# A change to a kernel

A Trainium2 kernel in raw Bass. Each change is traced through the code before it is run; then its result is given, and at the end why.

## The inputs

From the reference program:

~~~python
D_MODEL = 1024
BATCH = 1
SEQ = 1024
DEPTH = 2
GRID_W = 64
CTX_LEN = 256
NORM_EPS = 1e-6
ROPE_BASE = 10000.0
Q_BLOCK = 128
MLA_HEADS = 6
MLA_Q_RANK = 256
MLA_KV_RANK = 128
MLA_NOPE = 64
MLA_ROPE = 32
MLA_V = 64
MLA_WIDTH = MLA_HEADS * MLA_V
MLA_SCALE = (MLA_NOPE + MLA_ROPE) ** -0.5
SWA_HEADS = 6
SWA_KV_HEADS = 2
SWA_REP = SWA_HEADS // SWA_KV_HEADS
SWA_HEAD_DIM = 64
SWA_WINDOW = 128
SWA_WIDTH = SWA_HEADS * SWA_HEAD_DIM
SWA_SCALE = SWA_HEAD_DIM ** -0.5
CONV_CH = 256
CONV_K = 3
MIX_WIDTH = MLA_WIDTH + SWA_WIDTH + CONV_CH
IN_SPLITS = (MLA_Q_RANK, MLA_KV_RANK, MLA_ROPE, SWA_WIDTH, SWA_KV_HEADS * SWA_HEAD_DIM, SWA_KV_HEADS * SWA_HEAD_DIM, CONV_CH, CONV_CH, CONV_CH)
IN_WIDTH = sum(IN_SPLITS)
N_EXPERTS = 16
EXPERT_FF = 512
EC_CAPACITY_FACTOR = 2
N_MOD = 6
DEPTH_2 = 1
CHUNK = 64
PLE_DIM = 256
ROPE_THETA = 10000.0
GLA_HEADS = 4
GLA_WIDTH = D_MODEL // 2
GLA_DK = GLA_WIDTH // 2 // GLA_HEADS
GLA_DV = GLA_WIDTH // GLA_HEADS
GLA_GATE_RANK = 16
def setup_inputs(seed=0):
    out = dict(first_inputs(seed))
    for name, value in second_inputs(seed + 1).items():
        if name != "x":
            out[name + "_2"] = value
    return out
def setup_inputs(seed=0):
    import zlib
    import numpy as np
    out = dict(_drawn_inputs(seed))
    spreads = {}
    factors = {'norm1_g': 4.116,
     'mla_q_norm_g': 8.0,
     'mla_kv_norm_g': 8.0,
     'swa_sink': 8.0,
     'norm2_g': 4.761,
     'b_a_2': 2.957,
     'lam_q2_2': 8.0,
     'lam_k2_2': 8.0,
     'norm_ple_2': 3.056}
    for name, (base, spread) in spreads.items():
        noise = np.random.default_rng([zlib.crc32(name.encode()), seed]).standard_normal(out[name].shape)
        drawn = base * np.exp(spread * noise) if base else spread * noise
        out[name] = __import__('jax').numpy.asarray(drawn.astype(out[name].dtype))
    for name, factor in factors.items():
        out[name] = (out[name] * factor).astype(out[name].dtype)
    return out
~~~

## The kernel

This version passes the check below. Parts that the changes do not touch are left out, as marked.

~~~python
from contextlib import ExitStack, contextmanager
import math
import numpy as np
import concourse.bass as bass
from concourse import mybir
F32 = mybir.dt.float32
F32R = mybir.dt.float32r
BF16 = mybir.dt.bfloat16
U32 = mybir.dt.uint32
I32 = mybir.dt.int32
ALU = mybir.AluOpType
ACT = mybir.ActivationFunctionType
AX = mybir.AxisListType
P = 128
D = 1024
KD = D // P
NCTX, NLAT = 256, 1024
NT = NCTX + NLAT
TT = NT // P
CT = NCTX // P
EPS = 1e-6
LAYERS = 2
NE, FF = 16, 512
CAP_L, CAP_C = 2 * NLAT // NE, 2 * NCTX // NE
SLOTS = CAP_L + CAP_C
# ... lines 26 to 30 left out
NTS = NT + 4
XT0 = 0
HT0 = XT0 + KD * NTS
# ... lines 34 to 40 left out
def flat(ap):
    return ap.rearrange("p a n -> p (a n)")
class Links:
    def __init__(self, eng, sem):
        self.eng, self.sem, self.n, self.base = eng, sem, 0, 0
# ... lines 46 to 58 left out
        self.psum = ctx.enter_context(nc.psum_tensor("psum", [P, 8 * 512], F32))
        self.bank = [self.psum[:, 512 * b:512 * (b + 1)] for b in range(8)]
# ... lines 61 to 65 left out
        self.ident = const("ident", [P, P])
        self.ones = const("ones", [P, P])
# ... lines 68 to 79 left out
    def at(self, off, *shape, dt=F32):
        n = math.prod(shape)
        assert off + n <= ARENA, (off, shape)
        for r0, r1 in ((XT0, HT0), (HT0, PR0), (PR0, ARENA)):
            if dt == F32 and r0 <= off and off + n <= r1:
                start, size = r0, r1 - r0
                break
        else:
            head = off % 8
            start, size = off - head, head + n
        key = (start, size, dt)
        if dt != F32 or key not in self.tensors:
            name = f"words{start}_{len(self.tensors)}"
            self.tensors[key if dt == F32 else name] = t = self.nc.alloc_sbuf_tensor_at(
                name, [P, size], dt, offset=self.arena_at + 4 * start)
        else:
            t = self.tensors[key]
        v = t[:, off - start:off - start + n]
        if len(shape) == 2:
            v = v.rearrange("p (a b) -> p a b", a=shape[0])
        if len(shape) == 3:
            v = v.rearrange("p (a b c) -> p a b c", a=shape[0], b=shape[1])
        return v
# ... lines 103 to 107 left out
        mine, before = self.pools[self.turn % 2], self.pools[(self.turn + 1) % 2]
# ... lines 109 to 121 left out
def linear(k, M, KT, chunks, w_tile, rhs, evac, engines, wide=P, wring=FREE0, before=None, more=None):
    C = len(chunks)
# ... lines 124 to 185 left out
def pick(T, m, t0, n, rows=slice(0, P)):
# ... lines 187 to 195 left out
    def __init__(self, k, l, sem, ring, rows, banks, columns, groups, slots=4):
# ... lines 197 to 208 left out
        for kt in range(KD):
# ... lines 210 to 227 left out
        link = Links(dve, self.own)
# ... lines 229 to 231 left out
        at = l * 6 * KD
# ... lines 233 to 306 left out
            dve.tensor_scalar(k.negsink[:, :], k.vec[:, k.v["sink"]:k.v["sink"] + 6 * LAYERS], -1.0, None, ALU.mult)
# ... lines 308 to 312 left out
class Norm:
    def __init__(self, k, sem, src, dst, KT, chunks, gain, shift, at_, width=D, each=False, parts=None,
                 parked=None, banks=range(8)):
# ... lines 316 to 347 left out
        for c, (t0, n, kts) in enumerate(work):
# ... lines 349 to 354 left out
        for c, (t0, n, kts) in enumerate(self.work if self.parts else []):
# ... lines 356 to 364 left out
    def sums(self, pe, c):
        if c < len(self.work):
            k, (t0, n, kts) = self.k, self.work[c]
            for s, kt in enumerate(kts, self.upto[c]):
                pe.wait_ge(self.squared, s + 1)
                pe.matmul(k.bank[self.banks[c]][:, 0:n], k.ones[:, :], self.sq[:, s % 4, 0:n],
                          start=(kt == kts[0]), stop=(kt == kts[-1])).then_inc(self.summed, 1)
# ... lines 372 to 376 left out
        link = Links(dve, self.own)
        for c, (t0, n, kts) in enumerate(self.work):
# ... lines 379 to 405 left out
        t0, n = self.chunks[c]
# ... lines 407 to 412 left out
        for c, (t0, n) in enumerate(self.chunks):
# ... lines 414 to 416 left out
        for c, (t0, n) in enumerate(self.chunks):
# ... lines 418 to 421 left out
        for c, (t0, n) in enumerate(self.chunks):
# ... lines 423 to 432 left out
class Scaled:
    EARLY = 5
    def __init__(self, k, sem, src, chunks, gain, parts, ring, r, banks, first=None, width=D, slots=8, place=lambda c, kt: KD * c + kt + 1):
        self.RING, self.place = slots, place
# ... lines 437 to 440 left out
        self.hi_set, self.lo_set, self.squared, self.paired, self.summed, self.meaned, self.rooted, self.r_set, self.own = [sem() for _ in range(9)]
    def his(self, act, c, kts):
        t0, n = self.chunks[c]
        for kt in kts:
            act.activation(self.parts[0](kt, t0, n), self.src(kt, t0, n), ACT.Copy, scale=self.gain(kt, t0)).then_inc(self.hi_set, 1)
    def los(self, dve, c, kts):
        t0, n = self.chunks[c]
        for kt in kts:
            dve.wait_ge(self.hi_set, self.place(c, kt))
            dve.scalar_tensor_tensor(self.parts[1](kt, t0, n), self.src(kt, t0, n), self.gain(kt, t0),
                                     self.parts[0](kt, t0, n).bitcast(F32), ALU.mult, ALU.subtract).then_inc(self.lo_set, 1)
    def squares(self, act, c):
        t0, n = self.chunks[c]
# ... lines 454 to 461 left out
        for c, (t0, n) in enumerate(self.chunks):
# ... lines 463 to 466 left out
    def sums(self, pe, c):
        t0, n = self.chunks[c]
        if self.banks[c] in self.banks[:c] and not self.first:
            pe.wait_ge(self.meaned, self.banks.index(self.banks[c]) + 1)
        for w in range(self.sums_of):
            for p in range(KD // 2):
                s = KD // 2 * (self.sums_of * c + w) + p
                pe.wait_ge(self.paired, s + 1)
                pe.matmul(self.k.bank[self.banks[self.sums_of * c + w]][:, 0:n], self.k.ones[:, :],
                          self.sq[:, 2 * s % self.RING, 0:n], start=(p == 0), stop=(p == KD // 2 - 1)).then_inc(self.summed, 1)
    def means(self, dve, c):
        t0, n = self.chunks[c]
        dve.wait_ge(self.summed, KD // 2 * self.sums_of * (c + 1))
        bank = lambda w: self.k.bank[self.banks[self.sums_of * c + w]][:, 0:n]
        link = self.link(dve)
# ... lines 482 to 488 left out
    def link(self, dve):
        if self.linked is None:
            self.linked = Links(dve, self.own)
        return self.linked
    def roots(self, act, c):
        t0, n = self.chunks[c]
# ... lines 495 to 498 left out
    def inverses(self, dve, c):
        t0, n = self.chunks[c]
        for w in reversed(range(self.sums_of)):
            r = (self.r[w] if self.first else self.r)[:, t0:t0 + n]
            dve.wait_ge(self.rooted, self.sums_of * c + self.sums_of - w)
            dve.reciprocal(r, r).then_inc(self.r_set, 1)
    def wait_r(self, eng, c):
        eng.wait_ge(self.r_set, self.sums_of * (c + 1))
def scaled_linear(k, M, w_tile, scaled, wring, whi, evict, act_work=None, dve_work=None, sync_work=None, pe_work=None):
    raw, lo, hi = k.at(wring, 2, D), k.part(wring, 2, D), k.part(whi, 2, D)
    with k.stage() as (block, sem):
        loaded, full, free = sem(2), sem(4), sem(4)
        w_hi, w_lo, sent = sem(), sem(), sem()
        S = scaled(sem)
        C = len(S.chunks)
# ... lines 514 to 569 left out
        def _(dve):
            def split(n):
                dve.wait_ge(w_hi, n + 1)
                dve.tensor_tensor(lo[:, n % 2, :], raw[:, n % 2, :], hi[:, n % 2, :].bitcast(F32), ALU.subtract).then_inc(w_lo, 1)
# ... lines 574 to 598 left out
def split_linear(k, M, KT, chunks, w_tile, x, evac, engines, wring, make=None, before=None, beside=None, whi=None, wide=P):
    C, W = len(chunks), KT * wide
    raw, lo = k.at(wring, 2, W), k.part(wring, 2, W)
    hi = k.part(wring + 2 * W if whi is None else whi, 2, W)
    with k.stage() as (block, sem):
# ... lines 604 to 668 left out
        def _(dve):
            def split(n):
                dve.wait_ge(w_hi, n + 1)
                dve.tensor_tensor(lo[:, n % 2, :], raw[:, n % 2, :], hi[:, n % 2, :].bitcast(F32), ALU.subtract).then_inc(w_lo, 1)
# ... lines 673 to 677 left out
TAB0 = SV0 + 2 * NT
def prepare(k, l, with_ctx):
    PR = k.at(PR0, 15, NT)
    MIX = k.at(HT0, KD, NT)
    SV = k.at(SV0, NT // P * 2, P)
    cos, sin = k.at(TAB0, NLAT), k.at(TAB0 + NLAT, NLAT)
    mcos, msin = k.at(TAB0 + 2 * NLAT, NLAT), k.at(TAB0 + 3 * NLAT, NLAT)
    swap, tmp = k.at(TAB0 + 4 * NLAT, P), k.at(TAB0 + 4 * NLAT + P, 2, 512)
    tmpm = k.at(TAB0 + 4 * NLAT + P + 1024, NLAT)
# ... lines 687 to 689 left out
    with k.stage() as (block, sem):
# ... lines 691 to 696 left out
        def _(pe):
# ... lines 698 to 702 left out
            for g in range(3):
                pe.wait_ge(used, g + 1)
                for t in range(4 * g, min(4 * g + 4, NT // P)):
                    mm = pe.transpose(k.bank[g][:, (t % 4) * P:(t % 4) * P + P], PR[:, SVT, t * P:(t + 1) * P], k.ident[:, :])
                mm.then_inc(tfull, 1)
        @block.scalar
        def _(act):
            for g in range(3):
                act.wait_ge(tfull, g + 1)
                n = min(4, NT // P - 4 * g)
                act.activation(SV[:, 8 * g:8 * g + 2 * n, 0:64], k.bank[g][:, 0:n * P].rearrange("p (a b) -> p a b", b=64), ACT.Copy)
        @block.gpsimd
        def _(pool):
            pool.memset(SV[:, :, 64:P], 1.0)
# ... lines 717 to 719 left out
            for f in range(2):
                pool.wait_ge(y, f + 1)
                t0 = seq[0][0]
                pool.tensor_tensor(MIX[:, 6 + f, t0:NT], PR[:, CU + f, t0:NT], PR[:, CB + f, t0:NT], ALU.mult)
# ... lines 724 to 744 left out
                    link(dve.tensor_scalar(yy[:, t0:t0 + ln], zz[:, t0:t0 + ln], taps(1, f), None, ALU.mult))
                    link(dve.scalar_tensor_tensor(yy[:, t0 + 1:t0 + ln], zz[:, t0:t0 + ln - 1], taps(0, f),
                                                  yy[:, t0 + 1:t0 + ln], ALU.mult, ALU.add))
                    ins = dve.scalar_tensor_tensor(yy[:, t0:t0 + ln - 1], zz[:, t0 + 1:t0 + ln], taps(2, f),
                                                   yy[:, t0:t0 + ln - 1], ALU.mult, ALU.add)
                    if n == len(seq) - 1:
                        ins.then_inc(y, 1)
def window_attention(k, l, with_ctx):
# ... lines 753 to 771 stand in the diff
    tokens = lambda kind, b: (NCTX if kind else 0) + P * b
    band = lambda b: list(range(max(b - 1, 0), min(b + 2, NB)))
# ... lines 774 to 782 stand in the diff
        def _(pe):
            def scores(u):
                kind, b, h = units[u]
                g, f, n = h % 2, h // 2, u // H
                if h == 0:
                    if n == 0:
                        pe.wait_ge(blank, 2)
                    pe.wait_ge(k_lo, 2 * piece(u))
                    pe.wait_ge(q_lo, 2 * n + 2)
# ... lines 792 to 796 left out
                if kind:
# ... lines 798 to 802 left out
                for c0, k0, n_, ts in todo:
                    hide = [(c0 + P * x, masks[y]) for x, y in enumerate(ts) if y in masks]
                    pe.matmul(S[:, c0:c0 + n_], q2, keys[:, g, k0:k0 + n_], start=True, stop=False, skip_group_check=True)
                    mm = pe.matmul(S[:, c0:c0 + n_], q2, klo[:, g, k0:k0 + n_], start=False, stop=not hide, skip_group_check=True)
                    for c1, mask in hide:
                        mm = pe.matmul(S[:, c1:c1 + P], idb, mask, start=False, stop=True, skip_group_check=True)
                mm.then_inc(s_full, 1)
            def turned(u):
                pe.wait_ge(p_set, u + 1)
                if u:
                    pe.wait_ge(pt_a, u)
                    pe.wait_ge(pt_b, second(u)) if second(u) else None
                for t in range(tiles(u)):
                    mm = pe.transpose(k.bank[4 + t // 4][:, (t % 4) * P:(t % 4 + 1) * P], pr[:, u % 2, t * P:(t + 1) * P], k.ident[:, :])
                    if t == min(4, tiles(u)) - 1 or t == 4:
# ... lines 818 to 836 stand in the diff
                turned(u)
# ... lines 838 to 843 stand in the diff
        def _(pool):
            for g in range(2):
                pool.memset(klo[half(1 - g), g, :].bitcast(F32), 0.0).then_inc(blank, 1)
        @block.scalar
        def _(act):
            def keys_of(n):
                t0, nt = pieces[n]
                for g in range(2):
                    for r in (g, 1 - g):
                        ins = act.activation(keys[half(r), g, t0:t0 + nt], PR[half(g), SK, t0:t0 + nt], ACT.Copy)
                    ins.then_inc(k_hi, 1)
            def queries(n):
                if n >= 2:
                    act.wait_ge(s_full, H * (n - 1))
                t0 = tokens(*blocks[n])
# ... lines 859 to 874 stand in the diff
            if len(pieces) > 1:
# ... lines 876 to 890 stand in the diff
            def keys_of(n):
                t0, nt = pieces[n]
                for g in range(2):
                    dve.wait_ge(k_hi, 2 * n + g + 1)
                    dve.tensor_tensor(klo[half(g), g, t0:t0 + nt], PR[half(g), SK, t0:t0 + nt], keys[half(g), g, t0:t0 + nt].bitcast(F32),
                                      ALU.subtract).then_inc(k_lo, 1)
            def queries(n):
                t0 = tokens(*blocks[n])
                for g in range(2):
                    dve.wait_ge(q_hi, 2 * n + g + 1)
                    dve.tensor_tensor(qs[g][half(1 - g), n % 2, :, :], PR[half(g), SQ:SQ + 3, t0:t0 + P],
                                      qs[g][half(g), n % 2, :, :].bitcast(F32), ALU.subtract).then_inc(q_lo, 1)
            def maxima(u):
                h = units[u][2]
                dve.wait_ge(s_full, u + 1)
# ... lines 906 to 924 stand in the diff
                keys_of(1)
            maxima(1)
            for u in range(N):
                if tiles(u) > 4:
                    dve.wait_ge(t_full, count_t(u) + 2)
                    if u >= 2:
                        dve.wait_ge(pv_done, u - 1)
# ... lines 932 to 942 stand in the diff
    PR = k.at(PR0, 15, NT)
    QT, KT, V = k.at(XT0, 6, NT), k.at(KT0, 6, NT), k.at(V0, NT // P * 6, P)
    o = V0 + 6 * NT
    wk, wq, wv = k.at(o, 3, P), k.at(o + 384, 6, 2, P), k.at(o + 1920, 384)
    table, tmp = k.at(o + 2304, NLAT), k.at(o + 2304 + NLAT, 3, 512)
    latents = [(NCTX, 512), (NCTX + 512, 512)]
    items = [("k", t, t0, n) for t in range(3) for t0, n in [(0, NCTX)] + latents]
    items += [("q", h, t0, n) for h in range(6) for t0, n in ([(0, NCTX)] if with_ctx else []) + latents]
    items += [("v", t, t * P, P) for t in range(NT // P)]
    rotated = [x for x, (kind, _, t0, _) in enumerate(items) if kind == "q" and t0 >= NCTX]
    takes = lambda eng, x: {"k": True, "q": eng == "act" or x in rotated, "v": (items[x][1] % 2 == 0) == (eng == "act")}[items[x][0]]
    upto = lambda eng, x: sum(takes(eng, y) for y in range(x + 1))
    with k.stage() as (block, sem):
# ... lines 956 to 964 left out
        def _(pe):
            for x, (kind, m, t0, n) in enumerate(items):
                bank = k.bank[x % 8]
                if kind != items[x - 1][0] or x == 0:
                    pe.wait_ge({"k": k_in, "q": q_in, "v": v_in}[kind], 16)
# ... lines 970 to 972 left out
                if kind == "k":
                    pe.matmul(bank[:, 0:n], wk[:, m, :], PR[:, CKV, t0:t0 + n], start=True, stop=True).then_inc(full, 1)
                elif kind == "q":
# ... lines 976 to 982 left out
        def _(act):
            for x, (kind, m, t0, n) in enumerate(items):
# ... lines 985 to 988 left out
                if kind == "k":
                    ins = act.activation(KT[0:64, 2 * m, t0:t0 + n], bank[0:64, 0:n], ACT.Copy)
                elif kind == "q":
# ... lines 992 to 1000 left out
        def _(dve):
            for x, (kind, m, t0, n) in enumerate(items):
# ... lines 1003 to 1006 left out
                if kind == "k":
                    dve.tensor_copy(KT[0:64, 2 * m + 1, t0:t0 + n], bank[64:P, 0:n]).then_inc(out["dve"], 1)
                elif kind == "q":
# ... lines 1010 to 1019 left out
        def _(pool):
            pool.memset(V[:, :, 64:P], 1.0).then_inc(ones_set, 1)
            pool.wait_ge(ones_set, 1)
            for y, x in enumerate(rotated):
                kind, m, t0, n = items[x]
# ... lines 1025 to 1027 left out
def latent_attention(k, l, with_ctx):
    QT, KT, V, MIX = k.at(XT0, 6, NT), k.at(KT0, 6, NT), k.at(V0, NT // P * 6, P), k.at(HT0, KD, NT)
    H, R, LAG, ROW = 6, 4, 2, MLA_ROW
# ... lines 1031 to 1033 left out
    pt, rec = k.at(o, R, 512), k.at(o + R * 512, 512)
    pm, mx = k.at(o + (R + 1) * 512, 3, 4, 4), k.at(o + (R + 1) * 512 + 48, 3, 4)
    one = k.at(o + (R + 1) * 512 + 64, NT)
    units = []
# ... lines 1038 to 1040 left out
    N = len(units)
# ... lines 1042 to 1044 left out
        h, t0, n, keys = units[u]
# ... lines 1046 to 1062 left out
    with k.stage() as (block, sem):
        hi_set, lo_act, lo_set, one_set, a_full, a_max, m_set, m_full, m_row = [sem() for _ in range(9)]
        c_full, p_set, d_done, rec_set, o_out, own = [sem() for _ in range(6)]
        @block.tensor
        def _(pe):
            def rough(p):
                u, q, c0, n = pieces[p]
# ... lines 1070 to 1095 left out
            def values(x):
                u, t = steps[x]
                h, t0, n, keys = units[u]
                if t == 0 and u >= 2:
                    pe.wait_ge(o_out, 2 * (u - 1))
# ... lines 1101 to 1119 left out
        def _(act):
# ... lines 1121 to 1135 left out
            for x in range(len(steps)):
# ... lines 1137 to 1141 left out
                act.activation(pt[:, x % R, 0:n], k.bank[C_BANK[x % 2]][:, 0:n], ACT.Exp, scale=MLA_SCALE).then_inc(p_set, 1)
# ... lines 1143 to 1147 left out
        def _(pool):
            pool.memset(one[ROW:ROW + 1, :], 1.0).then_inc(one_set, 1)
            pool.wait_ge(one_set, 1)
            for h in range(1, H):
# ... lines 1152 to 1155 left out
                pool.tensor_tensor(k_lo[0:96, h % 2, :], KT[0:96, h, :], k_hi[0:96, h % 2, :].bitcast(F32), ALU.subtract).then_inc(lo_set, 1)
                pool.tensor_tensor(q_lo[0:96, h % 2, first:NT], QT[0:96, h, first:NT], q_hi[0:96, h % 2, first:NT].bitcast(F32),
                                   ALU.subtract).then_inc(lo_set, 1)
        @block.vector
        def _(dve):
            link = Links(dve, own)
            def maximum(p):
                u, q, c0, n = pieces[p]
# ... lines 1164 to 1166 left out
                dve.reduce_max(pm[:, u % 3, q, c0 // 512:c0 // 512 + 1], k.bank[S_BANK[p % 3]][:, 0:n], AX.X).then_inc(a_max, 1)
# ... lines 1168 to 1174 left out
            def outputs(u, half):
                h, t0, n, keys = units[u]
                c = slice(half * n // 2, (half + 1) * n // 2)
                bank = k.bank[O_BANK[u % 2]]
                dve.wait_ge(d_done, begin[u + 1])
                dve.reciprocal(rec[0:64, c], bank[64:P, c]).then_inc(rec_set, 1)
                dve.wait_ge(rec_set, 2 * u + half + 1)
                dve.tensor_tensor(MIX[64 * (h % 2):64 * (h % 2) + 64, h // 2, t0 + c.start:t0 + c.stop], bank[0:64, c], rec[0:64, c],
                                  ALU.mult).then_inc(o_out, 1)
            first = 0 if with_ctx else NCTX
            dve.wait_ge(hi_set, 1)
            dve.tensor_tensor(k_lo[0:96, 0, :], KT[0:96, 0, :], k_hi[0:96, 0, :].bitcast(F32), ALU.subtract).then_inc(lo_set, 1)
            dve.wait_ge(hi_set, 2)
            dve.tensor_tensor(q_lo[0:96, 0, first:NT], QT[0:96, 0, first:NT], q_hi[0:96, 0, first:NT].bitcast(F32),
                              ALU.subtract).then_inc(lo_set, 1)
# ... lines 1190 to 1203 left out
def mixed(k, l, with_ctx):
    XT, MIX = k.at(XT0, KD, NT), k.at(HT0, KD, NT)
# ... lines 1206 to 1210 left out
    residual(k, KD, KD, chunks, lambda m: tile_of(k.a["w_o"][l], m), parts, lambda m, t0: mod(k, l, 2, m, t0), parked,
             make=lambda sem: Parts(k, sem, MIX, KD, chunks, parts), beside=rest if l == 0 else None)
# ... lines 1213 to 1216 left out
def residual(k, M, KT, chunks, w_tile, rhs, gate, before=None, wring=FREE0, make=None, put=None, beside=None):
    XT = k.at(XT0, KD, NT)
# ... lines 1219 to 1238 left out
        t0 = chunks[0][0]
# ... lines 1240 to 1242 left out
def project_in(k, l, with_ctx):
    X, PR, MIX = k.at(XN0, KD, NT), k.at(PR0, 15, NT), k.at(HT0, KD, NT)
# ... lines 1245 to 1247 left out
    SV = k.at(SV0, NT // P * 2, P)
# ... lines 1249 to 1251 left out
    tmp, zeros, bias = k.at(o + NT + 4 * D, NLAT), k.at(SEL0 - D, D), k.at(o + NT + 4 * D + NLAT, 15, 2)
# ... lines 1253 to 1260 left out
    M = len(order)
# ... lines 1262 to 1264 left out
    tokens = [0 if with_ctx or n < 4 else NCTX for n in range(M)]
    first = 0 if with_ctx else NCTX
    q_parts = [(0, NCTX), (NCTX, 512), (NCTX + 512, 512)] if with_ctx else [(NCTX, 512), (NCTX + 512, 512)]
    at = {m: n for n, m in enumerate(order)}
# ... lines 1269 to 1272 left out
    with k.stage() as (block, sem):
# ... lines 1274 to 1279 left out
        S = Scaled(k, sem, lambda kt, t0, n: X[:, kt, t0:t0 + n], ALL, gain, parts, PR0, r, (6, 7, 6), slots=16,
                   place=lambda c, kt: 2 * kt + c + 1 if c < 2 else 2 * KD + kt + 1)
# ... lines 1282 to 1297 left out
        def _(pe):
            def sums(n):
                if n in (KV_SUMS, KV_SUMS + 1):
                    pe.wait_ge(kv_sq, 1)
                    if n == KV_SUMS:
                        for c in (1, 2):
                            t0, nt = ALL[c]
                            pe.matmul(k.bank[5 + c][:, 0:nt], k.ones[:, :], square[:, t0:t0 + nt], start=True, stop=True).then_inc(kv_sum, 1)
                    else:
                        pe.wait_ge(kv_mean, 2)
                        pe.matmul(k.bank[6][:, 0:NCTX], k.ones[:, :], square[:, 0:NCTX], start=True, stop=True).then_inc(kv_sum, 1)
                if n == TURN:
                    pe.wait_ge(ready, at[SVT] + 1)
                    for g in range(3):
                        if g == 0:
                            pe.wait_ge(kv_mean, 3)
                        if g == 2:
                            pe.wait_ge(own_sv, 1)
                        for t in range(4 * g, min(4 * g + 4, NT // P)):
                            mm = pe.transpose(k.bank[6 + g % 2][:, (t % 4) * P:(t % 4) * P + P], PR[:, SVT, t * P:(t + 1) * P], k.ident[:, :])
                        mm.then_inc(turned, 1)
                if n in (Q_SUMS, Q_SUMS + 1):
                    pe.wait_ge(q_sq, 2)
                    for c, (t0, nt) in enumerate(q_parts):
                        if (c < 2) != (n == Q_SUMS):
                            continue
                        if c < 2:
                            pe.wait_ge(own_sv, 3)
                        else:
                            pe.wait_ge(q_mean, 1)
                        for f, q in enumerate((square, square2)):
                            mm = pe.matmul(k.bank[6 + c % 2][:, 0:nt], k.ones[:, :], q[:, t0:t0 + nt], start=(f == 0), stop=(f == 1))
                        mm.then_inc(q_sum, 1)
# ... lines 1331 to 1545 left out
    with_ctx = l < LAYERS - 1
# ... lines 1547 to 1555 left out
def route(k, l, with_ctx):
    X, Y = k.at(XT0, KD, NT), k.at(HT0, KD, NT)
# ... lines 1558 to 1571 left out
    tiles = list(range(0 if with_ctx else CT, NT // P))
# ... lines 1573 to 1578 left out
    SUM, AFF, BACK, LISTS = 3, 2, 2, (4, 5, 3)
    ROW = (7, 0, 1)
    with k.stage() as (block, sem):
        ld, flip_in, sq_set, wp_set, shb_set, sh_full, sh_out, summed, part_set, folded = [sem() for _ in range(10)]
        meaned, rooted, r_set, y_set, row_full, row_out, added, fold_set = [sem() for _ in range(8)]
        sent = sem(3)
        sub, ex, aff, afft, top, back, own, late, turned = [sem() for _ in range(9)]
# ... lines 1586 to 1603 left out
        def _(pe):
# ... lines 1605 to 1626 left out
            def fold_part(c):
                which, t0, nt = chunks[c]
                pe.wait_ge(part_set, c + 1)
                for x in range(nt // P):
                    t = t0 // P + x
                    mm = pe.matmul(k.bank[SUM][:, 32 * t:32 * t + 32], parts[:, c, x * P:(x + 1) * P], fold, start=True, stop=True,
                                   skip_group_check=True)
                return mm
            def affinities():
                pe.wait_ge(aff, 1)
                for t in tiles:
                    rr = ctx_rows if t < CT else half_rows[(t - CT) // 4]
                    c0 = (t if t < CT else (t - CT) % 4) * P
# ... lines 1640 to 1697 left out
            mm.then_inc(back, 1)
        @block.scalar
        def _(act):
# ... lines 1701 to 1703 left out
            def store(m):
                act.wait_ge(added, m + 1)
                act.dma_start(rowsv[tiles[m]], rows[m % 3]).then_inc(sent[m % 3], 16)
            def row(m):
                if m == 0:
                    act.wait_ge(r_set, 1)
# ... lines 1710 to 1731 left out
            act.activation(sm[:, t_first:, :], sm[:, t_first:, :], ACT.Exp).then_inc(ex, 1)
# ... lines 1733 to 1755 left out
        def _(dve):
# ... lines 1757 to 1765 left out
            for w in range(len(sets)):
                dve.tensor_copy(shb[:, w], k.mods[:, shift0:shift0 + KD, w:w + 1].to_broadcast([P, KD, P])).then_inc(shb_set, 1)
            link(dve.tensor_tensor(fold, k.ident[:, 0:32], k.ident[:, 32:64], ALU.add))
            link(dve.tensor_tensor(fold, fold, k.ident[:, 64:96], ALU.add))
            dve.tensor_tensor(fold, fold, k.ident[:, 96:128], ALU.add).then_inc(fold_set, 1)
# ... lines 1771 to 1778 left out
            sums = k.bank[SUM][:, 32 * t_first:32 * NT // P].rearrange("p (t e) -> p t e", e=32)
            dve.tensor_scalar(r.rearrange("p (t a) -> p t a", a=1), sums[:, :, NE:NE + 1], 1.0 / D, EPS, ALU.mult, ALU.add).then_inc(meaned, 1)
            link(dve.tensor_copy(flat(cst), k.bank[SUM][:, 320:320 + 2 * NE]))
            dve.wait_ge(rooted, 1)
            dve.reciprocal(r, r).then_inc(r_set, 1)
            dve.wait_ge(r_set, 1)
# ... lines 1785 to 1789 left out
            dve.tensor_tensor(s, s, wide(st[:, 0, 0:n]), ALU.subtract).then_inc(sub, 1)
# ... lines 1791 to 1815 left out
            dve.wait_ge(back, 1)
# ... lines 1817 to 1826 left out
def experts(k, l, with_ctx):
    ring = k.at(HT0, 2, 12 * 1024)
    o = HT0 + 24 * 1024
    W = SLOTS if with_ctx else CAP_L
    side = (0, 1) if with_ctx else (1, 0)
    xg, xc = k.at(o, 2, D), k.at(o + 2 * D, 2, D)
# ... lines 1833 to 1841 left out
    groups = [(g, min(per, KD - g)) for g in range(0, KD, per)]
# ... lines 1843 to 1853 left out
    cslot = [slots[0:CAP_C, 2 + j:3 + j].bitcast(U32) for j in range(2)]
    lout, cout = slots[:, 4:5].bitcast(U32), slots[0:CAP_C, 5:6].bitcast(U32)
# ... lines 1856 to 1860 left out
    with k.stage() as (block, sem):
# ... lines 1862 to 1866 left out
        t_full, x_act, x_dve, gu_full, silu, hid_in, y_full, y_act, y_dve, yt_set = [sem() for _ in range(10)]
# ... lines 1868 to 1884 left out
        def _(pool):
# ... lines 1886 to 1891 left out
            def gather(e, j, steady):
                if steady:
                    pool.wait_ge(t_full, len(groups) * (e - 1))
# ... lines 1895 to 1899 left out
                if with_ctx:
                    hold(pool)
                    pool.tensor_copy(cslot[j], rc[0:CAP_C, sl(e)]).then_inc(idx_set, 1)
                    pool.wait_ge(idx_set, 2 * e + 2)
                    hold(pool)
                    pool.indirect_dma_start(xc[0:CAP_C, j, :], None, k.rows, bass.IndirectOffsetOnAxis(ap=cslot[j], axis=0)).then_inc(gc_in[j], 16)
            gather(0, 0, False)
            def body(i, first, last):
                for j in range(2):
# ... lines 1909 to 1920 left out
                    if with_ctx:
# ... lines 1922 to 1925 left out
                        pool.tensor_copy(cout, rc[0:CAP_C, sl(e)]).then_inc(out_idx, 1)
                        pool.wait_ge(out_idx, 2 * e + 2)
                        hold(pool)
                        pool.indirect_dma_start(acc, bass.IndirectOffsetOnAxis(ap=cout, axis=0), yc[0:CAP_C, j, :], None,
# ... lines 1930 to 1935 left out
        def _(pe):
            def transposes(e, i, j, steady):
                pe.wait_ge(g_in[j], 16 * i + 16)
                if with_ctx:
                    pe.wait_ge(gc_in[j], 16 * i + 16)
                for g, (k0, kn) in enumerate(groups):
                    if steady:
                        if g in GA:
                            pe.wait_ge(x_act, len(GA) * (e - 1) + GA.index(g) + 1)
                        else:
                            pe.wait_ge(x_dve, len(GV) * (e - 1) + GV.index(g) + 1)
# ... lines 1947 to 1955 stand in the diff
                for j in range(2):
                    e = 2 * i + j
                    pe.wait_ge(w_gu[j], 32 * i + 32)
                    pe.wait_ge(x_act, len(GA) * (e + 1))
                    pe.wait_ge(x_dve, len(GV) * (e + 1))
                    for m in range(4):
                        if not (first and j == 0 and m < 2):
                            pe.wait_ge(gated if thirds else hid_in, 4 * e + m - 1)
                        for u in range(2):
                            for kt in range(KD):
                                w0 = u * 4096 + kt * FF + m * P
                                mm = pe.matmul(k.bank[m % 2][:, u * W:(u + 1) * W], ring[:, side[j], w0:w0 + P],
                                               xgT[:, j, kt, 0:W], start=(kt == 0), stop=(kt == KD - 1))
# ... lines 1969 to 1975 left out
                    def down(bank, c0, c1, half):
                        for kt in range(4):
# ... lines 1978 to 1984 left out
                            mm = pe.matmul(k.bank[bank][0:c1 - c0, :], hid[:, j, kt, c0:c1], ring[:, side[j], w0:w0 + 512],
# ... lines 1986 to 1988 left out
                    if with_ctx:
                        if old:
                            pe.wait_ge(y_dve, 2 * e)
                        for kt in range(4):
                            for half in range(2):
                                w0, r0 = 8192 + kt * D + half * 512, 64 * half + 32 * (kt % 2)
                                mm = pe.matmul(k.bank[7][r0:r0 + CAP_C, :], hid[:, j, kt, CAP_L:SLOTS], ring[:, side[j], w0:w0 + 512],
                                               start=(kt < 2), stop=(kt >= 2), skip_group_check=True)
# ... lines 1997 to 2002 left out
        def take_x(eng, e, j, gs, done):
            for g in gs:
                k0, kn = groups[g]
                eng.wait_ge(t_full, len(groups) * e + g + 1)
                copy(eng, xgT[:, j, k0:k0 + kn, 0:W], k.bank[2 + g][:, 0:kn * W].rearrange("p (a b) -> p a b", b=W)).then_inc(done, 1)
        @block.scalar
        def _(act):
            def high_part(e, m):
                act.wait_ge(gated, 4 * e + m + 1)
                act.activation(hid_hi[:, m, 0:W], raw_hid[:, m % 2, 0:W], ACT.Copy).then_inc(h_hi, 1)
            take_x(act, 0, 0, GA, x_act)
            def body(i, first, last):
                for j in range(2):
                    e = 2 * i + j
                    for m in range(4):
# ... lines 2018 to 2020 left out
                        act.activation(sg[:, m % 2, 0:W], k.bank[m % 2][:, 0:W], ACT.Silu).then_inc(silu, 1)
# ... lines 2022 to 2043 left out
        def _(dve):
            def low_part(e, m):
                dve.wait_ge(h_hi, 4 * e + m + 1)
                dve.tensor_tensor(hid_lo[:, m, 0:W], raw_hid[:, m % 2, 0:W], hid_hi[:, m, 0:W].bitcast(F32), ALU.subtract).then_inc(hid_in, 1)
            take_x(dve, 0, 0, GV, x_dve)
            def body(i, first, last):
                for j in range(2):
                    e = 2 * i + j
                    for m in range(4):
# ... lines 2053 to 2063 left out
                        if m in (1, 2):
                            dve.wait_ge(d_hi, 2 * e + m)
                            w = pieces[m - 1]
                            dve.tensor_tensor(down_lo[:, side[j], w], ring[:, side[j], 8192:12288][:, w], down_hi[:, w].bitcast(F32), ALU.subtract).then_inc(d_lo, 1)
# ... lines 2068 to 2071 left out
                    if with_ctx:
# ... lines 2073 to 2075 left out
                        for h in range(2):
# ... lines 2077 to 2081 left out
                            dve.tensor_scalar(yc[0:CAP_C, j, cut], t, ac[0:CAP_C, sl(e)], None, ALU.mult).then_inc(y_dve, 1)
            pairs(dve, body)
def combine(k, l, with_ctx):
    XT = k.at(XT0, KD, NT)
    XM, XN = k.at(XM0, KD, NLAT), k.at(XN0, KD, NT)
    R = 8
    rows = k.at(PR0, R, D)
    tiles = list(range(0 if with_ctx else CT, TT))
    srcv = k.moe[l].rearrange("(t p) n -> t p n", p=P)
    with k.stage() as (block, sem):
# ... lines 2092 to 2099 left out
        def _(pe):
            for i in range(len(tiles)):
                pe.wait_ge(loaded[i % R], 16 * (i // R) + 16)
                for q in range(2):
# ... lines 2104 to 2106 left out
                    for f in range(4):
                        c0 = (4 * q + f) * P
# ... lines 2109 to 2123 left out
def second_half(k, l, gain):
    with_ctx = l < LAYERS - 1
    XT, HT = k.at(XT0, KD, NT), k.at(HT0, KD, NT)
# ... lines 2127 to 2132 left out
DH, DSCALE = 4, 64 ** -0.5
LAM_INIT = 0.8 - 0.6 * math.exp(0.0)
FFT = 22
GQ, GK, GA, GG, DQ, DK, GV, DV = 0, 2, 4, 5, 9, 13, 17, 21
NPROJ = 25
# ... lines 2138 to 2148 left out
def project2(k):
    X, PR = k.at(XM0, KD, NLAT), k.at(PR0, NPROJ, NLAT)
    col = lambda name, kt: k.vec[:, k.v[name] + kt:k.v[name] + kt + 1]
    both = k.gain[:, 0:KD, 0]
# ... lines 2153 to 2185 left out
        link = S.link(dve)
# ... lines 2187 to 2232 left out
        for kt in RES.get(n, ()):
            dve.scalar_tensor_tensor(X[:, kt, :], X[:, kt, :], col("final_g", kt), r1, ALU.mult, ALU.mult).then_inc(made["done"], 1)
    def act_work(act, n, free):
# ... lines 2236 to 2242 left out
        if n == DECAY:
            act.wait_ge(made["turned"], 8)
            for f in range(2):
                for c in range(2):
                    act.wait_ge(made["raw"], 2 * f + c + 1)
                    act.activation(db[f][:, 512 * c:512 * c + 512], k.bank[4 + 2 * f + c][:, :], ACT.Identity,
                                   bias=col("b_a", f)).then_inc(made["biased"], 1)
        if n == DECAY + 1:
            act.wait_ge(made["size"], 1)
            act.activation(eb, eb, ACT.Exp, scale=-1.0).then_inc(made["power"], 1)
# ... lines 2253 to 2279 left out
def linear_attention(k):
    PR, MIX = k.at(PR0, NPROJ, NLAT), k.at(HT0, KD, NT)
# ... lines 2282 to 2284 left out
    S, gate = k.at(PR0 + GV * NLAT, 2, NCH, P), PR[:, GG:GG + GH, :]
# ... lines 2286 to 2294 left out
    with k.stage() as (block, sem):
# ... lines 2296 to 2432 left out
        def _(dve):
# ... lines 2434 to 2466 left out
            def place(t):
                dve.wait_ge(turned, t + 1)
                if t == 0:
                    dve.wait_ge(grown, GH)
                tok = slice(t * P, (t + 1) * P)
                dve.tensor_tensor(MIX[:, 0:GH, NCTX + t * P:NCTX + (t + 1) * P], k.bank[t % 4].rearrange("p (a b) -> p a b", b=P),
                                  gate[:, :, tok], ALU.mult).then_inc(put, 1)
# ... lines 2474 to 2522 left out
def differential_attention(k):
    PR, MIX = k.at(PR0, NPROJ, NLAT), k.at(HT0, KD, NT)
# ... lines 2525 to 2531 left out
    units = [(h, i) for h in range(DH) for i in range(LT)]
    N = len(units)
    big = [i >= 4 for _, i in units]
    twos = lambda n: sum(big[:n])
    groups = lambda n: n + twos(n)
    base = lambda n, m: 1024 * m + (0 if big[n] else 512 * (n % 2))
    LATE = 3
    def sums(n, m):
        h, i = units[n]
        return st[:, n % 3, 1, 2:3] if m else s0[:, h, i:i + 1]
    carried = {LT * (h + 1) + LATE + q: (h, q) for h in range(DH - 1) for q in range(4)}
    with k.stage() as (block, sem):
        ld, vt, vt_a, s_full, nbs, ps, own, w2, tfull, t_a, t_d, of, oo = [sem() for _ in range(13)]
        ls, le, meaned, rooted, r_set, even, turned, put, sq = [sem() for _ in range(9)]
# ... lines 2546 to 2549 left out
        def _(pe):
# ... lines 2551 to 2594 left out
            def back(h, q, j):
                if q == 0:
                    pe.wait_ge(even, LT * (h + 1))
                if 4 * h + q > 1:
                    pe.wait_ge(put, 4 * h + q - 1)
                for x in range(2):
                    mm = pe.transpose(k.bank[6 + j][:, (2 + x) * P:(3 + x) * P], O[:, h % 2, 2 * q + x, :], k.ident[:, :])
                mm.then_inc(turned, 1)
# ... lines 2603 to 2626 left out
        def _(act):
            def exps(n, m):
                keys = (units[n][1] + 1) * P
                act.wait_ge(nbs, 2 * n + m + 1)
                if n >= 3:
                    act.wait_ge(tfull, groups(n - 2))
                act.activation(pr[:, n % 3, m, 0:keys], k.psum[:, base(n, m):base(n, m) + keys], ACT.Exp,
                               bias=st[:, n % 3, m, 1:2], scale=DSCALE, accum_out=sums(n, m)).then_inc(ps, 1)
            def weights(n):
# ... lines 2636 to 2638 left out
                kn = min(4, units[n][1] + 1)
# ... lines 2640 to 2683 left out
        def _(dve):
# ... lines 2685 to 2696 left out
            def rest(n):
                if big[n]:
# ... lines 2699 to 2701 left out
                    kn = units[n][1] + 1 - 4
# ... lines 2703 to 2714 left out
            def place(h, q, n):
                dve.wait_ge(turned, 4 * h + q + 1)
                dve.wait_ge(oo, n + 1)
                t0 = NCTX + 2 * q * P
                dve.tensor_scalar(MIX[:, 4 + h, t0:t0 + 2 * P], k.bank[6 + (LATE + q) % 2][:, 2 * P:4 * P], k.dgain[:, h:h + 1], None,
                                  ALU.mult).then_inc(put, 1)
# ... lines 2721 to 2756 left out
def feed_up(k):
    X, H = k.at(XF0, KD, NLAT), k.at(PR0, FFT, NLAT)
# ... lines 2759 to 2770 left out
        link = S.link(dve)
# ... lines 2772 to 2798 left out
def embed_and_finish(k):
    X = k.at(XT0, KD, NT)
# ... lines 2801 to 2808 left out
    with k.stage() as (block, sem):
        loaded, full = sem(2), sem(4)
        w_hi, w_lo, p_in, wp_in = [sem() for _ in range(4)]
        p_full, gated, sig, mixed_in, added, squared, gathered, t_full, t_mean, t_root, t_inv, scaled = [sem() for _ in range(12)]
        put = sem()
        out = sem(KD)
        S = Scaled(k, sem, lambda kt, t0, n: X[:, kt, NCTX + t0:NCTX + t0 + n], HALVES, lambda kt, t0: col("norm_ple", kt),
                   parts, ring, r, (6, 7))
# ... lines 2817 to 2974 left out
def feed_down(k, load_residual):
    XT, H = k.at(XT0, KD, NT), k.at(PR0, FFT, NLAT)
# ... lines 2977 to 2981 left out
    S = 2 * FFT
# ... lines 2983 to 3044 left out
def second_block(k):
    XT, HT, PR, MIX = k.at(XT0, KD, NT), k.at(HT0, KD, NT), k.at(PR0, NPROJ, NLAT), k.at(HT0, KD, NT)
# ... lines 3047 to 3059 left out
def layouts(i):
    f = lambda n: np.asarray(i[n])
    def tiles(w, cols, wide):
        K = w.shape[0]
        kp = min(K, P)
        w = w[:, cols] if cols is not None else w
        M = w.shape[1] // wide
        return np.ascontiguousarray(w.reshape(K // kp, kp, M, wide).transpose(2, 1, 0, 3).reshape(M, kp, -1))
# ... lines 3068 to 3085 left out
    kn = sum([span(h * 128, 64) for h in range(6)], [])
# ... lines 3087 to 3127 left out
    off, at = {}, 0
# ... lines 3129 to 3188 left out
~~~

## The check

Each version is built for the chip and then run in the instruction-level simulator with its race detector on. The run must end, and the outputs must be finite and agree with the reference within bounds. A version can fail by a data race, a semaphore race, a deadlock, NaN or inf, wrong values, a read of memory that it has not written, or a refusal by the build. The simulator fills memory that was never written with NaN and refuses most reads of bytes that still belong to an earlier tile.

## Change 1, to the kernel above

~~~diff
--- before.py
+++ after.py
@@ -753,19 +753,19 @@
     PR, MIX, SV = k.at(PR0, 15, NT), k.at(HT0, KD, NT), k.at(SV0, NT // P * 2, P)
     sink = k.negsink[:, 6 * l:6 * l + 6]
     prev, nxt, idb = (k.bmask[:, n * P:(n + 1) * P] for n in range(3))
-    NB, H = NLAT // P, 6
+    NB, H, WIDE = NLAT // P, 6, 72
     o = XT0
     keys, klo = k.part(o, 2, NT), k.part(o + 2 * NT, 2, NT)
     o += 4 * NT
     qs = [k.part(o + 6 * P * g, 2, 3, P) for g in range(2)]
     o += 12 * P
-    sinks, es = k.at(o, H, P), k.at(o + H * P, 2, P)
-    o += (H + 2) * P
+    heads = k.at(o, 2, H, 64)
+    o += 6 * P
     pr = k.at(o, 2, 5 * P)
     o += 10 * P
-    pt, rec = k.at(TAB0 + 1280, 2, 5, P), k.at(TAB0 + 1280 + 10 * P, 2, P)
-    mx, nb = k.at(o, 64), k.at(o + 64, 64)
-    assert o + 128 <= HT0
+    pt = k.at(TAB0 + 1280, 2, 5, P)
+    mx, nb, es = k.at(o, 64), k.at(o + 64, 64), k.at(o + 128, 2, 8)
+    assert o + 144 <= HT0
     blocks = ([(0, c) for c in range(CT)] if with_ctx else []) + [(1, b) for b in range(NB)]
     units = [(kind, b, h) for kind, b in blocks for h in range(H)]
     N = len(units)
@@ -774,9 +774,10 @@
     tiles = lambda u: CT + (len(band(units[u][1])) if units[u][0] else 0)
     second = lambda u: sum(tiles(n) > 4 for n in range(u))
     half = lambda g: slice(64 * g, 64 * g + 64)
+    sums = lambda n: k.bank[6 + n % 2][:, 0:H * WIDE].rearrange("p (h c) -> p h c", c=WIDE)
     with k.stage() as (block, sem):
         k_hi, k_lo, q_hi, q_lo, s_full, nb_set, p_set, sk_set, own = [sem() for _ in range(9)]
-        t_full, pt_a, pt_b, pv_done, r_set, o_out, blank = [sem() for _ in range(7)]
+        t_full, pt_a, pt_b, pv_done, args_set, o_out, blank, backed, placed = [sem() for _ in range(9)]
         pieces = ([(0, NCTX), (NCTX, NLAT)] if with_ctx else [(0, NT)])
         piece = lambda u: 2 if units[u][0] and with_ctx else 1
         @block.tensor
@@ -818,19 +819,23 @@
                         mm.then_inc(t_full, 1)
             def products(u):
                 kind, b, h = units[u]
-                if u >= 2:
-                    pe.wait_ge(o_out, u - 1)
-                pe.wait_ge(sk_set, u + 1)
-                out = k.bank[6 + u % 2][:, 0:P]
-                pe.matmul(out, es[:, u % 2, :], k.ident[:, :], start=True, stop=False)
+                n = u // H
+                if h == 0 and n >= 2:
+                    pe.wait_ge(placed, n - 1)
                 for t in range(tiles(u)):
                     if t == 0:
                         pe.wait_ge(pt_a, u + 1)
                     if t == 4:
                         pe.wait_ge(pt_b, second(u + 1))
                     tile = t if t < CT else CT + band(b)[t - CT]
-                    mm = pe.matmul(out, SV[:, 2 * tile + h % 2, :], pt[:, u % 2, t, :], start=False, stop=(t == tiles(u) - 1))
+                    mm = pe.matmul(k.bank[6 + n % 2][:, h * WIDE:h * WIDE + 65], pt[:, u % 2, t, :], SV[:, 2 * tile + h % 2, 0:65],
+                                   start=(t == 0), stop=(t == tiles(u) - 1), skip_group_check=True)
                 mm.then_inc(pv_done, 1)
+            def back(n):
+                pe.wait_ge(o_out, n + 1)
+                for f in range(3):
+                    mm = pe.transpose(k.bank[6 + n % 2][:, f * P:(f + 1) * P], flat(heads[:, n % 2, 2 * f:2 * f + 2, :]), k.ident[:, :])
+                mm.then_inc(backed, 1)
             scores(0)
             scores(1)
             for u in range(N):
@@ -838,6 +843,9 @@
                 if u + 2 < N:
                     scores(u + 2)
                 products(u)
+                if u > H and u % H == 2:
+                    back(u // H - 1)
+            back(N // H - 1)
         def count_t(u):
             return u + second(u)
         @block.gpsimd
@@ -859,16 +867,15 @@
                 for g in range(2):
                     act.activation(qs[g][half(g), n % 2, :, :], PR[half(g), SQ:SQ + 3, t0:t0 + P], ACT.Copy).then_inc(q_hi, 1)
             def exps(u):
-                h = units[u][2]
                 act.wait_ge(nb_set, u + 1)
                 if u >= 2:
                     act.wait_ge(t_full, count_t(u - 1))
                 n = tiles(u) * P
                 act.activation(pr[:, u % 2, 0:n], k.psum[:, 1024 * (u % 2):1024 * (u % 2) + n], ACT.Exp,
                                bias=nb[:, u:u + 1], scale=SWA_SCALE).then_inc(p_set, 1)
-                if u >= 2:
-                    act.wait_ge(pv_done, u - 1)
-                act.activation(es[:, u % 2, :], sinks[:, h, :], ACT.Exp, bias=nb[:, u:u + 1]).then_inc(sk_set, 1)
+            def sinks(n):
+                act.wait_ge(args_set, n + 1)
+                act.activation(es[:, n % 2, 0:H], es[:, n % 2, 0:H], ACT.Exp).then_inc(sk_set, 1)
             queries(0)
             keys_of(0)
             queries(1)
@@ -876,15 +883,17 @@
                 keys_of(1)
             exps(0)
             for u in range(N):
+                if u + 1 < N:
+                    exps(u + 1)
                 act.wait_ge(t_full, count_t(u) + 1)
                 if u >= 2:
                     act.wait_ge(pv_done, u - 1)
                 n = min(4, tiles(u))
                 act.activation(pt[:, u % 2, 0:n, :], k.bank[4][:, 0:n * P].rearrange("p (a b) -> p a b", b=P), ACT.Copy).then_inc(pt_a, 1)
-                if u + 1 < N:
-                    exps(u + 1)
                 if u % H == 2 and 2 <= u // H + 1 < len(blocks):
                     queries(u // H + 1)
+                if u % H == H - 1:
+                    sinks(u // H)
         @block.vector
         def _(dve):
             link = Links(dve, own)
@@ -906,19 +915,25 @@
                 n = tiles(u) * P
                 link(dve.reduce_max(mx[:, u:u + 1], k.psum[:, 1024 * (u % 2):1024 * (u % 2) + n], AX.X))
                 dve.tensor_scalar(nb[:, u:u + 1], mx[:, u:u + 1], -SWA_SCALE, sink[:, h:h + 1], ALU.mult, ALU.min).then_inc(nb_set, 1)
-            def outputs(u):
-                kind, b, h = units[u]
-                t0 = tokens(kind, b)
-                out = k.bank[6 + u % 2]
-                dve.wait_ge(pv_done, u + 1)
-                dve.reciprocal(rec[0:64, u % 2, :], out[64:P, 0:P]).then_inc(r_set, 1)
-                dve.wait_ge(r_set, u + 1)
-                dve.tensor_tensor(MIX[half(h % 2), 3 + h // 2, t0:t0 + P], out[0:64, 0:P], rec[0:64, u % 2, :], ALU.mult).then_inc(o_out, 1)
+            def arguments(n):
+                dve.wait_ge(nb_set, H * (n + 1))
+                dve.tensor_tensor(es[:, n % 2, 0:H], nb[:, H * n:H * (n + 1)], sink, ALU.subtract).then_inc(args_set, 1)
+            def outputs(n):
+                e = es[:, n % 2, 0:H]
+                per_head = e.rearrange("p (h a) -> p h a", a=1)
+                dve.wait_ge(sk_set, n + 1)
+                dve.wait_ge(pv_done, H * (n + 1))
+                if n >= 2:
+                    dve.wait_ge(backed, n - 1)
+                link(dve.tensor_tensor(per_head, sums(n)[:, :, 64:65], per_head, ALU.add))
+                link(dve.reciprocal(e, e))
+                dve.tensor_tensor(heads[:, n % 2], sums(n)[:, :, 0:64], per_head.to_broadcast([P, H, 64]), ALU.mult).then_inc(o_out, 1)
+            def place(n):
+                t0 = tokens(*blocks[n])
+                dve.wait_ge(backed, n + 1)
+                dve.tensor_copy(MIX[:, 3:6, t0:t0 + P], k.bank[6 + n % 2][:, 0:3 * P].rearrange("p (f c) -> p f c", c=P)).then_inc(placed, 1)
             queries(0)
             keys_of(0)
-            link(dve.memset(sinks[:, :, 0:64], -1e30))
-            for h in range(H):
-                link(dve.tensor_scalar(sinks[:, h, 64:P], k.ones[:, 0:64], sink[:, h:h + 1], -1.0, ALU.mult, ALU.mult))
             maxima(0)
             queries(1)
             if len(pieces) > 1:
@@ -932,11 +947,17 @@
                     dve.tensor_copy(pt[:, u % 2, 4, :], k.bank[5][:, 0:P]).then_inc(pt_b, 1)
                 if u + 2 < N:
                     maxima(u + 2)
-                if u:
-                    outputs(u - 1)
+                    if (u + 2) % H == H - 1:
+                        arguments((u + 2) // H)
+                if u > H:
+                    if u % H == 1:
+                        outputs(u // H - 1)
+                    if u % H == 4:
+                        place(u // H - 1)
                 if u % H == 2 and 2 <= u // H + 1 < len(blocks):
                     queries(u // H + 1)
-            outputs(N - 1)
+            outputs(N // H - 1)
+            place(N // H - 1)
 KT0, V0 = PR0 + 6 * NT, PR0 + 12 * NT
 MLA_ROW = 96
 def latent_projections(k, l, with_ctx):
@@ -1947,9 +1968,13 @@
                     for kt in range(k0, k0 + kn):
                         c0 = (kt - k0) * W
                         mm = pe.transpose(k.bank[2 + g][:, c0:c0 + P], xg[:, j, kt * P:(kt + 1) * P], k.ident[:, :])
-                        if with_ctx:
-                            mm = pe.transpose(k.bank[2 + g][:, c0 + P:c0 + W], xc[0:CAP_C, j, kt * P:(kt + 1) * P],
-                                              k.ident[0:CAP_C, 0:CAP_C])
+                    if not with_ctx:
+                        mm.then_inc(t_full, 1)
+                for g, (k0, kn) in enumerate(groups if with_ctx else []):
+                    for kt in range(k0, k0 + kn):
+                        c0 = (kt - k0) * W
+                        mm = pe.transpose(k.bank[2 + g][:, c0 + P:c0 + W], xc[0:CAP_C, j, kt * P:(kt + 1) * P],
+                                          k.ident[0:CAP_C, 0:CAP_C])
                     mm.then_inc(t_full, 1)
             transposes(0, 0, 0, False)
             def body(i, first, last):
~~~

### Trace

1. Hunks in order.
 a. `window_attention` layout: `sinks`, `rec` and the wide `es` go; `heads` (2,6,64) and a small `es` (2,8) come; the tail bound becomes `o + 144 <= HT0`.
 b. `sums(n)` views bank 6+n%2, columns 0:432, as (6,72); `r_set` goes; `args_set`, `backed`, `placed` come.
 c. PE `products`: operands swapped, 65 output columns per head, one bank per block; new `back(n)`.
 d. PE loop: `back` at u%6==2, and once after the loop.
 e. ACT: per-unit sink exponent becomes `sinks(n)`; `exps(u+1)` moves ahead of the `pt` copy.
 f. DVE: `arguments`, `outputs`, `place` per block; the sink fill goes.
 g. `experts` transposes: the context ones move to a second loop that carries `t_full`.

2. Layout. From `o` after `qs`: `heads` takes 2·6·64 = 768 words, and `o += 6 * P` is 768. `pr` takes 1280. `mx`, `nb`, `es` take 64+64+16 = 144. The old tail was 8P+10P+128, the new one 6P+10P+144, so it shrinks by 240 words. `nb` indices reach 59 with context (10 blocks × 6), under 64. `pt` keeps its address. Closed.

3. Meaning of `products`. lhsT = `pt[:, u % 2, t, :]` is keys × queries and rhs = `SV[:, 2 * tile + h % 2, 0:65]` is keys × (64 values and a one), so the result is queries × 65. Is column 64 a one? The body of `project_in` that fills its own SV is left out, but the old `outputs` divided by rows 64:P made from those same columns. Both operands come from `k.at`, so F32. Head 5 spans columns 360 to 425, within 512: one bank.

4. Does `start=(t == 0)` of head h+1 destroy head h? By the Trainium skill's PSUM page, `first_mm` clears written bits over the bank, not data, and only an open group would lose its sum. `products(u)` runs all its tiles before the next unit, and matmuls complete in program order, so no two groups are open at once. In the loop `back` is called between `products` calls and targets the other parity; the last `back` comes after all of them. The sums survive.

5. Sink term. `negsink` is -sink, so `nb = min(-scale*max, -sink)`. `arguments` gives nb - (-sink) = sink + nb, at most 0. `sinks` exponentiates it with the default scale and bias, giving exp(sink - m), the quantity the removed `es` columns added. `outputs` adds it to column 64, inverts, and scales columns 0:64. The add and the multiply each have one PSUM and one SBUF input, which is legal for VectorE. `link` separates the add, the reciprocal and the multiply.

6. Head order. `heads[:, n % 2, 2 * f:2 * f + 2, :]` flattened has column 64·(h%2)+d. Its transpose puts that on partition 64·(h%2)+d, and `place` copies to `MIX[:, 3:6, ...]`, so head h lands at half h%2 of row 3+h//2, as the removed line wrote. All 768 words of a `heads` pair are written over two blocks, each half before its own `back`.

7. Bank 6/7 ownership, block 0. Products 0..5 raise `pv_done` to 6; `outputs(0)` at DVE u=7 waits 6 and `sk_set` 1, then sets `o_out` 1. PE `back(0)` at u=8 waits `o_out` 1, overwrites bank 6 columns 0:384, `backed` 1. `place(0)` at DVE u=10 waits `backed` 1, then `placed` 1. `products(12)`, n=2, waits `placed` 1. Middle, n=4: `products(24)` waits 3, meaning `place(2)`. Last, n=9: `back(9)` after the loop waits `o_out` 10, and DVE's trailing `outputs(9)` and `place(9)` match. Every write and read of a bank by two engines is separated by a wait.

8. Reuse of `heads` and `es`. `outputs(n)` for n>=2 waits `backed` n-1, the transposes of block n-2. `arguments(2)` at DVE u=15 rewrites `es[0]`: `outputs(0)` finished before `back(0)`, whose `backed` was awaited by `place(0)` at u=10. ACT's earlier exponent was awaited through `sk_set`. `sinks(n)` waits `args_set` n+1. The `nb` values read by `arguments(n)` are covered by `wait_ge(nb_set, H * (n + 1))`, whose last increment is `maxima(6n+5)` directly ahead.

9. Can the moved `exps(u+1)` lock up? At ACT trip u it needs `nb_set` u+2, from DVE trip u-1, which needs `scores(u+1)` from PE trip u-1, ahead of `products(u-1)`. `turned(u-1)` before it needs `p_set` u and `pt_a` u-1, both from ACT trips up to u-2 (exps(u-1) is in trip u-2). The DVE prefix in trip u-1 needs `pv_done` u-2, products(u-3). All point backwards. For `pr` reuse, `t_full` >= `count_t(u)` covers all transposes before unit u, freeing the slot of u-1. Part of `scores` is left out, but its visible waits are unchanged.

10. Can the new waits lock up? `arguments(0)` at DVE u=3 follows maxima(5). `sinks(0)` ends ACT trip 5. `outputs(m-1)` at DVE trip 6m+1 needs PE trip 6m-1 and ACT trip 6m-1. `back(m-1)` at PE trip 6m+2 needs DVE trip 6m+1; that trip's maxima(6m+3) needs scores of PE trip 6m+1. `place(m-1)` at DVE trip 6m+4 needs PE trip 6m+2. `products(6m)` needs `placed` m-1 from DVE trip 6m-2. In the last block the guard `u + 2 < N` still admits u+2 = N-1, so `arguments(9)` is issued at u=57. No cycle. With N=48 the same offsets hold, n ending at 7.

11. ACT `pt` copy. `pt[u % 2]` still waits `pv_done` u-1, and `products` still waits `pt_a` u+1 and `pt_b`. Removing the `sk_set` wait from PE is matched by removing the `es` matmul; the removed `r_set` has no printed waiter left.

12. `experts`. With context W=160 and, reading `xgT` widths, three `kt` slices of 160 fit a bank, so the groups are at most banks 2 to 4. The first loop waits on `x_act`/`x_dve` for expert e-1, whose copies wait for earlier `t_full`. The second loop writes the remaining 32 columns and increments once per group, so `t_full` still rises by `len(groups)` per expert. Group g's reader waits for `len(groups) * e + g + 1`, reached only after both of its parts, since PE completes in order. `gc_in` is awaited at the top. Without context the increment stays in the first loop and the second is empty. The gather's wait on `t_full` takes an expert's full count, reached only after all its transposes, so it frees `xg` and `xc` safely.

13. Weighing. No race, cycle, unwritten read or illegal operand is found. The riskiest new access is `back(n)` overwriting the bank that `outputs(n)` reads, closed by `pe.wait_ge(o_out, n + 1)`, with `placed` closing the next use. Residual risk lies in the hidden lines of `scores` and `Links`. The forecast is a pass.

Verdict before the run: it passes the check (chance of passing: 88 in 100).

### Result

The version passed the check. It also gave the right result on a Trainium2 chip.

## Why change 1 passed

A near version failed with a data race:

~~~text
PsumBankConflict: PSUM bank conflict (core 0): PE WRITE(psum) and the earlier DVE READ(psum) both use PSUM bank 5, partitions 0-31, and nothing orders them: the earlier instruction is DVE instruction #247 and engine PE is only synchronized with DVE instructions through #246.
Prior Instruction I-3865 : DVE TensorCopy wait:S[stage0_16]>=2 out=[dt.float32@words10272_1_51_set+3968:[[10272, 128], [1280, 3], [1, 128]]] in=[dt.float32@psum_set+2688:[[4096, 128], [1, 384]]]  update:S[stage0_17]++1
[cut]
~~~

From that version to this one:

~~~diff
--- before.py
+++ after.py
@@ -822,5 +822,5 @@
                 n = u // H
                 if h == 0 and n >= 2:
-                    pe.wait_ge(o_out, n - 1)
+                    pe.wait_ge(placed, n - 1)
                 for t in range(tiles(u)):
                     if t == 0:
@@ -834,8 +834,6 @@
             def back(n):
                 pe.wait_ge(o_out, n + 1)
-                if n:
-                    pe.wait_ge(placed, n)
                 for f in range(3):
-                    mm = pe.transpose(k.bank[5][:, (1 + f) * P:(2 + f) * P], flat(heads[:, n % 2, 2 * f:2 * f + 2, :]), k.ident[:, :])
+                    mm = pe.transpose(k.bank[6 + n % 2][:, f * P:(f + 1) * P], flat(heads[:, n % 2, 2 * f:2 * f + 2, :]), k.ident[:, :])
                 mm.then_inc(backed, 1)
             scores(0)
@@ -934,5 +932,5 @@
                 t0 = tokens(*blocks[n])
                 dve.wait_ge(backed, n + 1)
-                dve.tensor_copy(MIX[:, 3:6, t0:t0 + P], k.bank[5][:, P:4 * P].rearrange("p (f c) -> p f c", c=P)).then_inc(placed, 1)
+                dve.tensor_copy(MIX[:, 3:6, t0:t0 + P], k.bank[6 + n % 2][:, 0:3 * P].rearrange("p (f c) -> p f c", c=P)).then_inc(placed, 1)
             queries(0)
             keys_of(0)
~~~

The easiest place to break is the transposed output's bank. `back(n)` puts it in `k.bank[6 + n % 2]`, which `outputs(n)` has just read; `pe.wait_ge(o_out, n + 1)` orders that. `place(n)` reads the same bank, and the next PE writer, `products` of block n+2, stops on `pe.wait_ge(placed, n - 1)`, which with its own n covers that read.

The near version used bank 5, columns 128 to 511. The message's offset 2688 is 5·512+128, and its wait for 2 on the seventeenth semaphore (`backed`) makes the read `place(1)`. The PE writer is not named; likely it is `turned(18)`, the first unit with five tiles, whose fifth tile goes to bank 5. Its `pt_b` wait is skipped because `second(18)` is 0. Its `p_set` wait reaches DVE only through `maxima(18)`, issued just before `place(1)` in DVE trip 16, which fits #246 and #247. The near version's `placed` wait stood only in `back`, so `turned` escaped it.

The deciding rule is in the message and the Trainium skill's PSUM page: two engines on one bank and quadrant need ordering, even at disjoint columns.

The trace in hindsight. Step 7 decided it: it follows banks 6 and 7 through `o_out`, `backed` and `placed`, and its counts recompute (`products(12)` waits 1, `products(24)` waits 3, `back(9)` waits 10). Step 12 takes the group width from left-out lines, and steps 9 and 13 leave the hidden parts of `scores` and `Links` open. The passing run settles these doubts for the simulator, and the correct chip result for that chip run. The trace did not compare banks 4 and 5, which `back` and `place` do not touch in this version.

To carry over. When a change puts a new PE result into a PSUM bank read by another engine, list every later PE writer of that bank in the same quadrants and check that each waits, directly or through a chain, for that read, even at other columns.
